# A change to a kernel

A Trainium2 kernel in Tile. Each change is traced through the code before it is run; then its result is given, and at the end why.

## The inputs

From the reference program:

~~~python
D_MODEL = 1024
BATCH = 1
SEQ = 512
DEPTH = 1
CHUNK = 64
Q_BLOCK = 128
N_MEM = 256
HEAD_DIM = 64
A_HEADS = 4
A_QK_DIM = HEAD_DIM
A_V_DIM = 2 * HEAD_DIM
B_HEADS = 8
B_DIM = HEAD_DIM
B_LEFT_CHUNKS = 8
B_BAND = B_LEFT_CHUNKS + 1
REL_CLIP = 128
C_HEADS = 4
C_DIM = 128
D_FF = 2816
ROPE_THETA = 10000.0
EPS = 1e-6
NEG = -1e30
N_BRANCH = 3
A_Q = A_HEADS * 2 * A_QK_DIM
A_V = A_HEADS * A_V_DIM
B_W = B_HEADS * B_DIM
C_W = C_HEADS * C_DIM
BRANCH_W = 512
IN_COLS = 2 * A_Q + A_V + 3 * B_W + C_W
_first_inputs = first_inputs
_narrow_inputs = first_inputs
MEM_LEN = 256
NSA_HEADS = 16
NSA_KV_GROUPS = 4
NSA_HPG = NSA_HEADS // NSA_KV_GROUPS
CMP_LEN = 32
CMP_STRIDE = 16
CMP_HIDDEN = 256
SEL_BLOCK = 64
SEL_TOPK = 8
WINDOW = 512
ROPE_THETA_2 = 500000.0
ROPE_DIM = HEAD_DIM // 4
RNN_WIDTH = D_MODEL
RNN_BLOCKS = 16
RNN_BLOCK_DIM = RNN_WIDTH // RNN_BLOCKS
CONV_WIDTH = 4
RGLRU_C = 8.0
XATTN_HEADS = 4
XATTN_WIDTH = XATTN_HEADS * HEAD_DIM
D_FF_2 = 4 * D_MODEL
def setup_inputs(seed=0):
    out = dict(first_inputs(seed))
    for name, value in second_inputs(seed + 1).items():
        if name != "x":
            out[name + "_2"] = value
    return out
def setup_inputs(seed=0):
    import zlib
    import numpy as np
    out = dict(_drawn_inputs(seed))
    spreads = {}
    factors = {'mem_2': 8.0,
     'g_mix_2': 8.0,
     'w_in_2': 8.0,
     'cmp_pos_k_2': 8.0,
     'cmp_pos_v_2': 64.0,
     'w_cmp_k1_2': 8.0,
     'w_cmp_k2_2': 8.0,
     'w_cmp_v1_2': 8.0,
     'w_cmp_v2_2': 8.0,
     'conv_w_2': 64.0,
     'conv_b_2': 64.0,
     'w_rg_a_2': 64.0,
     'b_rg_a_2': 64.0,
     'w_rg_i_2': 64.0,
     'b_rg_i_2': 64.0,
     'rg_lambda_2': 64.0,
     'g_mem_2': 8.0,
     'w_mem_kv_2': 8.0,
     'w_xo_2': 8.0,
     'w_o_2': 8.0,
     'g_mlp_2': 64.0,
     'g_final_2': 8.062,
     'w_up_2': 6.456,
     'w_down_2': 5.896}
    for name, (base, spread) in spreads.items():
        noise = np.random.default_rng([zlib.crc32(name.encode()), seed]).standard_normal(out[name].shape)
        drawn = base * np.exp(spread * noise) if base else spread * noise
        out[name] = __import__('jax').numpy.asarray(drawn.astype(out[name].dtype))
    for name, factor in factors.items():
        out[name] = (out[name] * factor).astype(out[name].dtype)
    return out
~~~

## The kernel

This version passes the check below. Parts that the changes do not touch are left out, as marked.

~~~python
import math
from contextlib import ExitStack
import numpy as np
import concourse.bass as bass
import concourse.tile as tile
from concourse import mybir
F32 = mybir.dt.float32
F32R = mybir.dt.float32r
I32 = mybir.dt.int32
AF = mybir.ActivationFunctionType
ALU = mybir.AluOpType
AX = mybir.AxisListType
P = 128
T = 512
D = 1024
KD = D // P
# ... lines 17 to 35 left out
    out, at = {}, 0
# ... lines 37 to 40 left out
COL_AT, N_COLS = offsets(COLS)
CST_AT, N_CST = offsets(CSTS)
class Kern:
    def __init__(self, ctx, tc, A, out):
        self.tc, self.nc, self.A, self.out = tc, tc.nc, A, out
        pool = lambda name, bufs, **k: ctx.enter_context(tc.tile_pool(name=name, bufs=bufs, **k))
        self.cp = pool("cp", 1)
        self.wp = pool("wp", 3)
# ... lines 49 to 54 left out
    def nm(self, s):
        self.uid += 1
        return f"{s}_{self.uid}"
    def scope(self, psum, **pools):
        ctx = ExitStack()
        for name, bufs in zip(("ps_acc", "ps_s", "ps_t", "ps_o"), psum):
            setattr(self, name, ctx.enter_context(
                self.tc.tile_pool(name=self.nm(name), bufs=bufs, space=bass.MemoryType.PSUM)) if bufs else None)
        for name, bufs in pools.items():
            setattr(self, name, ctx.enter_context(self.tc.tile_pool(name=self.nm(name), bufs=bufs)))
        return ctx
    def ux(self, dt=F32):
        return self.xp.tile([P, T], dt, tag="ux", name=self.nm("ux"))
    def u(self, shape=(P, T), dt=F32):
        return self.up.tile(list(shape), dt, tag="u", name=self.nm("u"))
    def tmp(self, shape=(P, T), dt=F32):
        return self.tp.tile(list(shape), dt, tag="tmp", name=self.nm("tmp"))
    def e_tile(self):
        return self.ep.tile([P, T], F32, tag="e", name=self.nm("e"))
    def small(self, n, dt=F32, tag="sm"):
        return self.sp.tile([P, n], dt, tag=f"{tag}{n}", name=self.nm(f"{tag}{n}"))
    def acc(self):
        return self.ps_acc.tile([P, T], F32, tag="acc", name=self.nm("acc"))
    def pst(self):
        return self.ps_t.tile([P, T], F32, tag="pt", name=self.nm("pt"))
    def pss(self):
        return self.ps_s.tile([P, T], F32, tag="ps", name=self.nm("ps"))
    def pso(self):
        return self.ps_o.tile([P, T], F32, tag="po", name=self.nm("po"))
    def col(self, name, i=0, n=1):
        at, _ = COL_AT[name]
        return self.cols[:, at + i:at + i + n]
    def cst(self, name, i=0, n=None):
        at, m = CST_AT[name]
        return self.csts[:, at + i:at + i + (m if n is None else n)]
    def mm3(self, out, ah, al, bh, bl, start, stop):
        mm = self.nc.tensor.matmul
        mm(out, al, bh, start=start, stop=False)
        mm(out, ah, bl, start=False, stop=False)
        mm(out, ah, bh, start=False, stop=stop)
    def split(self, hi, lo, src):
        self.nc.scalar.copy(hi, src)
        self.nc.vector.tensor_tensor(lo, src, hi.bitcast(F32), ALU.subtract)
    def split_scaled(self, hi, lo, src, scale):
        self.nc.scalar.activation(hi, src, AF.Copy, scale=scale)
        self.nc.vector.scalar_tensor_tensor(lo, src, scale, hi.bitcast(F32), ALU.mult, ALU.subtract)
    def transpose(self, out, in_):
        self.nc.tensor.transpose(out, in_, self.ident[:in_.shape[0], :in_.shape[0]])
    def rsqrt(self, v, n):
        V = self.nc.vector
# ... lines 105 to 109 left out
        for _ in range(3):
# ... lines 111 to 114 left out
    def wload(self, src, n=1024):
        raw = self.wp.tile([P, n], F32, tag="raw", name=self.nm("raw"))
        hi = self.wp.tile([P, n], F32R, tag="whi", name=self.nm("whi"))
        lo = self.wp.tile([P, n], F32R, tag="wlo", name=self.nm("wlo"))
        self.nc.sync.dma_start(raw, src)
        self.split(hi, lo, raw)
        return hi, lo
    def fm(self, src, xh, xl, m=P, ps=None, start=True, stop=True):
        kt = len(xh)
        wh, wl = self.wload(src, kt * m)
        n = xh[0].shape[-1]
        ps = self.acc() if ps is None else ps
        for k in range(kt):
            self.mm3(ps[:m, :n], wh[:, k * m:(k + 1) * m], wl[:, k * m:(k + 1) * m], xh[k], xl[k],
# ... lines 129 to 143 stand in the diff
    def norm_start(self, n=T):
        s = self.Norm()
        s.n, s.S, s.S2, s.xh, s.xl = n, None, None, [], []
        return s
    def sumsq(self, acc, x):
        sq = self.tmp((P, x.shape[-1]))
        self.nc.scalar.activation(sq, x, AF.Square)
        if acc is None:
            return sq
        s2 = self.tp.tile([P, x.shape[-1]], F32, tag="ssq", name=self.nm("ssq"), bufs=2)
        self.nc.vector.tensor_tensor(s2, acc, sq, ALU.add)
# ... lines 155 to 162 left out
        ps = self.pst()
# ... lines 164 to 168 left out
    def rs_of(self, sums, dim, n):
        v = self.small(n)
        self.nc.vector.tensor_scalar(v, sums, 1.0 / dim, EPS, ALU.mult, ALU.add)
        return self.rsqrt(v, n)
    def broadcast(self, rs, n=T):
        ps = self.pst()
# ... lines 175 to 182 left out
        s.rsP = self.rs_of(self.tok_sums(s.S, s.n), D, s.n // P)
# ... lines 184 to 186 left out
        nc, A = self.nc, self.A
# ... lines 188 to 199 left out
    def consts_1(self):
        nc, A = self.nc, self.A
        V = nc.vector
        g = self.b1.tile([P, 4, 64], F32, name="a_gain")
        for i, nmn in enumerate(("a_q_norm", "a_k_norm")):
            src = A[nmn]
            nc.scalar.dma_start(g[:, 2 * i, :], bass.AP(tensor=src.tensor, offset=src.offset, ap=[[0, P], [1, 64]]))
            for j in range(2):
                nc.scalar.dma_start(g[:, 2 * i + 1, 32 * j:32 * j + 32],
                                    bass.AP(tensor=src.tensor, offset=src.offset + 32 * (1 - j), ap=[[0, P], [1, 32]]))
# ... lines 210 to 220 stand in the diff
        V.tensor_tensor(pr, self.cols[:, al:al + 4:2], self.cols[:, al + 1:al + 4:2], ALU.mult)
        ps = self.pst()
        nc.tensor.matmul(ps[:, 0:2], self.ones[:64, :], pr[:64, :], start=True, stop=True)
        ex = self.small(2)
# ... lines 225 to 228 left out
        V.tensor_scalar(self.nlam, self.nlam, -lam_init, None, ALU.add)
        self.qg = self.cp.tile([P, 2], F32, name="qg")
        V.tensor_scalar(self.qg[:, 0:1], self.col("b_q_norm"), 0.125, None, ALU.mult)
        V.tensor_scalar(self.qg[:, 1:2], self.col("c_q_norm"), 128 ** -0.5, None, ALU.mult)
    def swiglu(self, s, gu, down, after):
        nc, V, A = self.nc, self.nc.vector, self.A
        for gi, (j0, nj) in enumerate(FF_GROUPS):
            hh, hl = [], []
            for j in range(j0, j0 + nj):
                pg = self.fm(A[gu][j, 0], s.xh, s.xl)
# ... lines 239 to 248 left out
            for m in range(KD):
                ps = self.fm(A[f"{down}{gi}"][m], hh, hl)
                V.scalar_tensor_tensor(self.x[m], ps, 0.5, self.x[m], ALU.mult, ALU.add)
                if gi == len(FF_GROUPS) - 1:
                    after(m)
    def spill(self, tiles, name):
        d = self.dp.tile([len(tiles), P, T], F32, tag=name, name=self.nm(name))
        for i, t in enumerate(tiles):
            self.nc.scalar.dma_start(d[i], t)
        return d
    def reload(self, d, n, alloc):
        out = []
        for i in range(n):
            t = alloc()
# ... lines 263 to 309 stand in the diff
                src = ps[:, j * 256:(j + 1) * 256].rearrange("p (h d) -> p h d", d=dim)
# ... lines 311 to 332 stand in the diff
        e = self.e_tile()
        self.nc.vector.tensor_tensor_reduce(e[:, :k], src, mask, 1.0, -3e38, ALU.add, ALU.max, m)
# ... lines 335 to 346 stand in the diff
            for qt in range(4):
                K = (qt + 1) * P
                q = slice(qt * P, (qt + 1) * P)
                m, nm, l, r = self.small(2), self.small(2), self.small(2), self.small(2)
                es = []
                for c in range(2):
                    ps = self.pss()
                    rows = slice(64 * c, 64 * c + 64)
                    self.mm3(ps[:, :K], qh[rows, q], ql[rows, q], kh[rows, :K], kl[rows, :K], True, True)
                    es.append(self.soft(ps[:, :K], mask[:, T - K:], nm[:, c:c + 1], m[:, c:c + 1], l[:, c:c + 1], K))
                V.reciprocal(r, l)
                w = self.small(1)
# ... lines 359 to 361 left out
                V.scalar_tensor_tensor(a[:, :K], es[1][:, :K], w, a[:, :K], ALU.mult, ALU.add)
                pt = self.pst()
                for b in range(qt + 1):
                    self.transpose(pt[:, b * P:(b + 1) * P], a[:, b * P:(b + 1) * P])
                ah = self.pp.tile([P, 1024], F32R, tag="pTh", name=self.nm("pTh"))
# ... lines 367 to 373 stand in the diff
                nc.scalar.activation(sq, o[:, q], AF.Square, scale=st[:, qt:qt + 1], accum_out=ss[:, qt:qt + 1])
            f = self.rs_of(ss, P, 4)
            V.tensor_tensor(f, f, st[:, 0:4], ALU.mult)
            V.tensor_scalar(f, f, 1.0 - (0.8 - 0.6 * math.exp(-0.3 * 0)), None, ALU.mult)
            on = self.tmp()
            V.tensor_tensor(on.rearrange("p (t d) -> p t d", t=4), o.rearrange("p (t d) -> p t d", t=4),
                            f.unsqueeze(2).to_broadcast([P, 4, P]), ALU.mult)
            pt = self.pst()
            for qt in range(4):
                self.transpose(pt[:, qt * P:(qt + 1) * P], on[:, qt * P:(qt + 1) * P])
# ... lines 384 to 397 stand in the diff
                ph = self.pp.tile([P, 1024], F32R, tag="pTh", name=self.nm("pTh"))
                pl = self.pp.tile([P, 1024], F32R, tag="pTl", name=self.nm("pTl"))
                ph3 = ph.rearrange("p (b q) -> p b q", b=4)
                pl3 = pl.rearrange("p (b q) -> p b q", b=4)
                for j in range(2):
                    qt = 2 * hf + j
                    K = (qt + 1) * P
                    q = slice(qt * P, (qt + 1) * P)
                    m, nm, l = self.small(1), self.small(1), self.small(1)
                    ps = self.pss()
                    self.mm3(ps[:, :K], qh[rows, q], ql[rows, q], kh[rows, :K], kl[rows, :K], True, True)
                    e = self.soft(ps[:, :K], bm[:, T - K:], nm, m, l, K)
                    V.reciprocal(l, l)
                    V.tensor_scalar(e[:, :K], e[:, :K], l, None, ALU.mult)
                    pt = self.pst()
                    for b in range(qt + 1):
                        self.transpose(pt[:, b * P:(b + 1) * P], e[:, b * P:(b + 1) * P])
                    pt3 = pt.rearrange("p (b q) -> p b q", b=4)
                    self.split(ph3[:, :qt + 1, j * P:(j + 1) * P], pl3[:, :qt + 1, j * P:(j + 1) * P], pt3[:, :qt + 1, :])
                nb = 2 * hf + 2
# ... lines 418 to 424 stand in the diff
            nc.scalar.copy(low[0:64, :], o[64:128, :])
            if h % 2 == 0:
                t = self.op.tile([P, T], F32, tag="ot", name=self.nm("ot"))
# ... lines 428 to 438 stand in the diff
                for j in range(2):
                    q = slice((2 * hf + j) * P, (2 * hf + j + 1) * P)
# ... lines 441 to 447 stand in the diff
            nc.scalar.copy(t, o)
            nc.scalar.dma_start(od[h], t)
    def mem_operand(self, name, gain):
        nc, V = self.nc, self.nc.vector
        xs, S = [], None
        for m in range(KD // 2):
            t = self.zp.tile([P, T], F32, tag="z", name=self.nm("z"))
            nc.scalar.dma_start(t.rearrange("p (k n) -> p k n", k=2), self.A[name][:, 2 * m:2 * m + 2, :])
            xs.append(t)
            S = self.sumsq(S, t)
        S2 = self.bp.tile([P, 256], F32, tag="ssqm", name=self.nm("ssqm"), bufs=1)
        V.tensor_tensor(S2, S[:, :256], S[:, 256:], ALU.add)
        rsB = self.broadcast(self.rs_of(self.tok_sums(S2, 256), D, 2), 256)
        xh, xl = [], []
        for m in range(KD // 2):
            h, l = self.u(dt=F32R), self.u(dt=F32R)
            for j in range(2):
                s = slice(j * 256, (j + 1) * 256)
                V.scalar_tensor_tensor(xs[m][:, s], xs[m][:, s], self.col(gain, 2 * m + j), rsB, ALU.mult, ALU.mult)
            self.split(h, l, xs[m])
            for j in range(2):
                s = slice(j * 256, (j + 1) * 256)
                xh.append(h[:, s])
                xl.append(l[:, s])
        return xh, xl
# ... lines 473 to 479 stand in the diff
            ol.append(l)
        for m in range(KD):
            pg = self.fm(A["w_gate"][n * KD + m], s.xh, s.xl)
            g = self.tmp()
            V.tensor_tensor(g, pg, s.rsB, ALU.mult)
            nc.scalar.activation(g, g, AF.Sigmoid, bias=self.col("b_gate", n * KD + m))
            pb = self.fm(A["w_branch"][n, m], oh, ol)
            if n == 0:
                y = self.ux()
                V.tensor_tensor(y, pb, g, ALU.mult)
                self.y.append(y)
            else:
                V.tensor_tensor(g, pb, g, ALU.mult)
                V.tensor_tensor(self.y[m], self.y[m], g, ALU.add)
    def mix_1(self, s, after):
        nc, V, A = self.nc, self.nc.vector, self.A
# ... lines 496 to 519 stand in the diff
    def out_proj(self, w, xd, after):
        V = self.nc.vector
        yh, yl = [], []
        for y in self.y:
            h, l = self.u(dt=F32R), self.u(dt=F32R)
            self.split(h, l, y)
            yh.append(h)
            yl.append(l)
        self.x = self.reload(xd, KD, self.ux)
        for m in range(KD):
# ... lines 530 to 532 left out
    def consts_2(self):
        nc, V = self.nc, self.nc.vector
        G = nc.gpsimd
# ... lines 536 to 538 left out
        nc.scalar.activation(e, a, AF.Exp, scale=-1.0)
# ... lines 540 to 555 left out
    def partial_rope(self, z, heads, c, s):
        V = self.nc.vector
        p = z.shape[0]
        z3 = z.rearrange("p (h d) -> p h d", d=64)
        b = self.bp.tile([P, 128], F32, tag="pr_b", name=self.nm("pr_b"), bufs=2)
        b3 = b[:p, :heads * 16].rearrange("p (h d) -> p h d", d=16)
        for j in range(2):
            V.tensor_tensor(b3[:, :, 8 * j:8 * j + 8], z3[:, :, 8 - 8 * j:16 - 8 * j],
                            s[:p, 8 * j:8 * j + 8].unsqueeze(1).to_broadcast([p, heads, 8]), ALU.mult)
        V.tensor_tensor(z3[:, :, 0:16], z3[:, :, 0:16], c[:p].unsqueeze(1).to_broadcast([p, heads, 16]), ALU.mult)
# ... lines 566 to 589 stand in the diff
                for gg in range(2):
                    rows = slice(64 * gg, 64 * gg + 64)
# ... lines 592 to 598 stand in the diff
        sw, _ = COL_AT[pos + "_sw"]
        Z = []
        for i in range(4):
            z = self.u()
            Z.append(z)
        for f in range(2):
            ps = self.fm(A[wkv][f], s.xh, s.xl)
            kv = self.tmp()
            V.tensor_tensor(kv, ps, s.rsB, ALU.mult)
            for gg in range(2):
                g = 2 * f + gg
                rows = slice(64 * gg, 64 * gg + 64)
                src = kv[rows, :].rearrange("p (n l) -> p l n", l=16)
                top, bot = (pn, sw) if gg == 0 else (sw, pn)
                for i in range(4):
                    ls = slice(4 * i, 4 * i + 4)
                    z3 = Z[i].rearrange("p (l n) -> p l n", l=4)
# ... lines 616 to 622 left out
        ps = self.acc()
        for c in range(4):
            zh, zl = self.u(dt=F32R), self.u(dt=F32R)
            self.split(zh, zl, Z[c])
            wh, wl = self.wload(A[w1][c])
# ... lines 628 to 633 left out
        pt = self.pst()
        for j in range(2):
            self.transpose(pt[:, j * P:(j + 1) * P], hid[:, j * P:(j + 1) * P])
        hh, hl = self.tmp((P, 256), F32R), self.tmp((P, 256), F32R)
        self.split(hh, hl, pt[:, :256])
        wh, wl = self.wload(A[w2], 128)
        ps = self.acc()
# ... lines 641 to 644 left out
    def nsa_prep(self, s):
        nc, V, A = self.nc, self.nc.vector, self.A
        kc = self.compress(s, "w_kc", "w_cmp_k1_2", "w_cmp_k2_2", "cmp_pos_k_2")
        z = self.bp.tile([P, P], F32, tag="kc", name=self.nm("kc"), bufs=1)
# ... lines 649 to 651 left out
        pt = self.pst()
# ... lines 653 to 655 left out
        vc = self.compress(s, "w_vc", "w_cmp_v1_2", "w_cmp_v2_2", "cmp_pos_v_2")
        vz = self.cp.tile([32, 4, 64], F32, name="vz")
        for g in range(4):
            nc.scalar.copy(vz[:, g, :], vc[32 * g:32 * g + 32, :])
        self.vc = self.cp.tile([32, 4, 2, 64], F32R, name="vc")
        self.split(self.vc[:, :, 0, :], self.vc[:, :, 1, :], vz)
        ps = self.fm(A["w_ng"], s.xh, s.xl, m=48)
        g48 = self.tmp()
        V.tensor_tensor(g48[:48, :], ps[:48, :], s.rsB[:48, :], ALU.mult)
        nc.scalar.activation(g48[:48, :], g48[:48, :], AF.Sigmoid)
        pt = self.pst()
        for t in range(4):
            self.transpose(pt[:, t * 48:(t + 1) * 48], g48[:48, t * P:(t + 1) * P])
        self.gates = self.cp.tile([P, 4, 16, 3], F32, name="gates")
# ... lines 670 to 683 stand in the diff
        g = 2 * f + gg
        rows = slice(64 * gg, 64 * gg + 64)
        (ksh, ksl), (kwh, kwl) = kT
        mask = self.cst("mask_a")
        yn = [self.yp.tile([P, T], F32, tag="yn", name=self.nm("yn")) for _ in range(2)]
        for qt in range(4):
            K = (qt + 1) * P
            q = slice(qt * P, (qt + 1) * P)
            o = self.pso()
            sc = self.bp.tile([P, 4, 32], F32, tag="sc", name=self.nm("sc"), bufs=2)
            for hp in range(2):
                m, nm, l = (self.small(4) for _ in range(3))
                es = []
                for j in range(2):
                    i = 2 * hp + j
                    qh, ql = (t[rows, q] for t in qT[i])
# ... lines 700 to 728 left out
                for b in range(2):
# ... lines 730 to 733 left out
                    for j in range(2):
                        x = es[2 * j + b]
                        V.tensor_scalar(x[:, :K], x[:, :K], l[:, 2 * j + b:2 * j + b + 1], None, ALU.mult)
                        pt = self.pst()
# ... lines 738 to 756 left out
            pt = self.pst()
            for i in range(4):
                self.transpose(pt[:32, i * P:(i + 1) * P], sc[:, i, :])
            ch = self.bp.tile([32, T], F32R, tag="ch", name=self.nm("ch"), bufs=1)
            cl = self.bp.tile([32, T], F32R, tag="cl", name=self.nm("cl"), bufs=1)
            self.split(ch, cl, pt[:32, :])
            v = self.vc[:, g].rearrange("p s d -> p (s d)")
            mm(o, v, cl, start=False, stop=False)
            mm(o, v, ch, start=False, stop=True)
            low = self.tmp()
            nc.scalar.copy(low[0:64, :], o[64:128, :])
            for i in range(4):
                s = slice(i * P, (i + 1) * P)
# ... lines 770 to 782 stand in the diff
        for k in range(1, 4):
# ... lines 784 to 789 stand in the diff
            pg = self.acc()
# ... lines 791 to 799 stand in the diff
        nc.scalar.activation(r, r, AF.Tanh, scale=self.nc8[:, m:m + 1])
        a2 = xc
        G.tensor_tensor(a2, a, a, ALU.mult)
# ... lines 803 to 816 stand in the diff
        return self.fp.tile([P, T], F32R, tag="hid", name=self.nm("hid"), bufs=20)
    def rt(self, tag, dt=F32):
        return self.bp.tile([P, T], dt, tag=tag, name=self.nm(tag))
    def merge(self, s, i, g):
        pm = self.fm(self.A["w_mg"][i], s.xh, s.xl)
        self.nc.vector.tensor_tensor(g, pm, s.rsB, ALU.mult)
        self.nc.scalar.activation(g, g, AF.Sigmoid)
        return g
    def cross(self, s):
# ... lines 826 to 842 stand in the diff
            qx = self.tmp()
            V.scalar_tensor_tensor(qx, ps, 0.125, s.rsB, ALU.mult, ALU.mult)
            qh, ql = self.u(dt=F32R), self.u(dt=F32R)
            self.split(qh, ql, qx)
            kh, kl = kT[f]
            ox = self.rt("ox")
            for j2 in range(2):
                h = 2 * f + j2
                rows = slice(64 * j2, 64 * j2 + 64)
# ... lines 852 to 870 left out
        V, A = self.nc.vector, self.A
# ... lines 872 to 882 left out
    def mem_soft(self, ps):
        nc, V = self.nc, self.nc.vector
        nm, l = self.small(2), self.small(2)
# ... lines 886 to 891 left out
        pt = self.pst()
        for j in range(2):
            s = slice(j * 256, (j + 1) * 256)
            V.tensor_scalar(e[:, s], e[:, s], l[:, j:j + 1], None, ALU.mult)
            for b in range(2):
                self.transpose(pt[:, b * 256 + j * P:b * 256 + (j + 1) * P], e[:, j * 256 + b * P:j * 256 + (b + 1) * P])
        ph = self.pp.tile([P, 1024], F32R, tag="pTh", name=self.nm("pTh"))
        pl = self.pp.tile([P, 1024], F32R, tag="pTl", name=self.nm("pTl"))
        self.split(ph[:, :T], pl[:, :T], pt)
# ... lines 901 to 912 stand in the diff
                kT, vt = self.nsa_kv(s, f)
                sets[f] = (self.nsa_q(s, f), kT, vt)
            def group(f, gg):
                yn[f] += self.nsa_group(f, gg, *sets[f])
            def gate(f):
                for m in range(4 * f, 4 * f + 4):
                    g = self.merge(s, m, self.tmp())
                    V.tensor_tensor(g, g, yn[f][m - 4 * f], ALU.mult)
                    V.tensor_tensor(self.y[m], self.y[m], g, ALU.add)
# ... lines 922 to 931 left out
    def mlp(self, s, after):
        nc, V, A = self.nc, self.nc.vector, self.A
        for gi, (j0, nj) in enumerate(MLP_GROUPS):
            hh, hl = [], []
# ... lines 936 to 944 left out
            for m in range(KD):
                ps = self.fm(A[f"w_down{gi}"][m], hh, hl)
                V.tensor_tensor(self.x[m], ps, self.x[m], ALU.add)
                if gi == len(MLP_GROUPS) - 1:
                    after(m)
    def run(self):
        nc, V = self.nc, self.nc.vector
        s2, s3, s4, s5 = (self.norm_start() for _ in range(4))
        with self.scope((6, 0, 2, 0), fp=1):
            self.setup()
            s = self.norm_start()
            for m in range(KD):
                self.norm_part(s, self.x[m], self.col("ffn1_norm", m))
# ... lines 958 to 964 stand in the diff
        gg = self.cp.tile([P, KD], F32, name="gg")
        V.tensor_tensor(gg, self.col("final_norm", 0, KD), self.col("g_mix_2", 0, KD), ALU.mult)
        def after(m):
            self.norm_part(s4, self.x[m], gg[:, m:m + 1])
            xg = self.tmp()
            nc.scalar.activation(xg, self.x[m], AF.Copy, scale=self.col("final_norm", m))
            s4.S2 = self.sumsq2(s4.S2, xg)
        with self.scope((6, 0, 2, 0), fp=1):
            self.swiglu(s3, "w_gu2", "w_d2_", after)
            rs1 = self.rs_of(self.tok_sums(s4.S), D, 4)
# ... lines 975 to 978 left out
            s4.rsP = self.cp.tile([P, 4], F32, name="rsP4")
# ... lines 980 to 989 left out
        with self.scope((6, 0, 2, 0), fp=1):
# ... lines 991 to 998 left out
        V = self.nc.vector
# ... lines 1000 to 1008 left out
def cst_array():
    c = np.zeros((P, N_CST), np.float32)
    def put(name, v):
        at, n = CST_AT[name]
# ... lines 1013 to 1030 left out
    half = 32
# ... lines 1032 to 1036 left out
    inv = (np.float32(1.0) / np.power(np.float64(500000.0), e).astype(np.float32)).astype(np.float32)
# ... lines 1038 to 1040 left out
    co, si = rope(np.tile(16 * np.arange(32) + 31, 4), inv)
    put("cos_c", co)
    put("sin_c", si)
    return c
def fm_chunks(w, m=P):
    k, n = w.shape
# ... lines 1047 to 1053 stand in the diff
    A["xT"] = g("x")[0].T.reshape(KD, P, T).transpose(1, 0, 2)
    A["memT"] = g("mem")[0].T.reshape(KD, P, 256).transpose(1, 0, 2)
    A["mem2T"] = g("mem_2")[0].T.reshape(KD, P, 256).transpose(1, 0, 2)
    for i in (1, 2):
        wg, wu, wd = (g(f"ffn{i}_{n}")[0] for n in ("wg", "wu", "wd"))
        A[f"w_gu{i}"] = np.stack([fm_chunks(wg), fm_chunks(wu)], 1)
# ... lines 1060 to 1068 stand in the diff
    A["w_out"] = fm_chunks(g("w_out")[0])
    widths = (1024, 256, 256, 256, 256, 256, 256, 48, 1024, 1024, 256, 3072)
    (q, kc, vc, ks, vs, kw, vw, ng, xr, gr, qx, mg) = np.split(g("w_in_2")[0], np.cumsum(widths)[:-1], axis=1)
    q = q.reshape(D, 2, 2, 4, 64).transpose(0, 1, 3, 2, 4).reshape(D, 1024)
    A["w_q"] = tm_chunks(q)
    A["w_kv"] = tm_chunks(np.concatenate([w[:, P * f:P * f + P] for f in range(2) for w in (ks, kw, vs, vw)], 1))
    A["w_kc"], A["w_vc"] = fm_chunks(kc), fm_chunks(vc)
    A["w_ng"] = fm_chunks(ng, 48)[0]
    A["w_xr"], A["w_gr"], A["w_qx"], A["w_mg"] = fm_chunks(xr), fm_chunks(gr), fm_chunks(qx), fm_chunks(mg)
    for n in ("w_cmp_k1_2", "w_cmp_v1_2"):
        A[n] = g(n)[0].reshape(2, 4, 4, 64, 256).transpose(1, 0, 3, 2, 4).reshape(4, P, 4 * 256)
    for n in ("w_cmp_k2_2", "w_cmp_v2_2"):
        A[n] = fm_chunks(g(n)[0], 64)[0]
    rg = np.zeros((KD, P, 2, P), np.float32)
    for i, n in enumerate(("w_rg_a_2", "w_rg_i_2")):
        w = g(n)[0].reshape(KD, 2, 64, 64)
# ... lines 1085 to 1091 stand in the diff
    for j, (a, n) in enumerate(MLP_GROUPS):
        A[f"w_down{j}"] = fm_chunks(g("w_down_2")[0][a * P:(a + n) * P])
    rel = np.arange(P)[:, None] + (T - P) - np.arange(T)[None, :]
    A["relb"] = g("b_rel_bias")[0][:, np.clip(rel, -P, P) + P]
    A["a_q_norm"], A["a_k_norm"] = g("a_q_norm")[0], g("a_k_norm")[0]
    cols = np.zeros((P, N_COLS), np.float32)
    for n, k in COLS:
        if n.startswith("cmp_pos"):
            sw = n.endswith("_sw")
            v = g(n[:-3] if sw else n)[0].reshape(2, 16, 64)
# ... lines 1102 to 1109 left out
        at, _ = COL_AT[n]
# ... lines 1111 to 1127 left out
~~~

## The check

Each version is built for the chip and then run in the instruction-level simulator with its race detector on. The run must end, and the outputs must be finite and agree with the reference within bounds. A version can fail by a data race, a semaphore race, a deadlock, NaN or inf, wrong values, a read of memory that it has not written, or a refusal by the build. The simulator fills memory that was never written with NaN and refuses most reads of bytes that still belong to an earlier tile. Tile gives a tile its slot at its first write; tiles of one tag take their slots in the order in which the code first writes them, while other ready work may be reordered; a deadlock over slots is found when the kernel is built. The race detector takes semaphore waits and drains, with what follows from them, as order. Queue order serves between TensorE's matmuls and transposes, except in the row-tile case below; on another engine it does not order a compute instruction's write after an earlier compute instruction's read, whatever the distance. It also counts as data races, when nothing orders them, two engines on one PSUM bank and 32-partition quadrant, reads included; two matmuls from different row tiles of one tiling mode into one bank and quadrant; and two Pool instructions in which different Q7 cores both read or both write the same 16 partitions, the cores being counted from each operand's start partition. A wait on an engine's compute instruction covers its earlier compute instructions. Most reads of SBUF or PSUM bytes last written under another tensor's name are refused, padding included.

## Change 1, to the kernel above

~~~diff
--- before.py
+++ after.py
@@ -129,15 +129,16 @@
                      start and k == 0, stop and k == kt - 1)
         return ps
     def tmaj(self, src, xh, xl, toks):
-        pss = [self.acc() for _ in range(toks)]
-        for c in range(4):
+        pss = [self.acc() for _ in range(toks // 2)]
+        for c in range(2):
             wh, wl = self.wload(src[c])
             for t in range(toks):
-                for j in range(2):
-                    k = 2 * c + j
+                for j in range(4):
+                    k = 4 * c + j
                     s = slice(t * P, (t + 1) * P)
-                    self.mm3(pss[t], xh[k][:, s], xl[k][:, s], wh[:, j * T:(j + 1) * T],
-                             wl[:, j * T:(j + 1) * T], k == 0, k == KD - 1)
+                    w = slice(j * 256, (j + 1) * 256)
+                    self.mm3(pss[t // 2][:, (t % 2) * 256:(t % 2 + 1) * 256], xh[k][:, s], xl[k][:, s],
+                             wh[:, w], wl[:, w], k == 0 and t % 2 == 0, k == KD - 1)
         return pss
     class Norm:
         pass
@@ -210,11 +211,11 @@
         V.tensor_scalar(g[:, 0:2, :], g[:, 0:2, :], 0.125, None, ALU.mult)
         cs = self.cst("cos_a").rearrange("p (t d) -> p t d", t=4)
         sn = self.cst("sin_a").rearrange("p (t d) -> p t d", t=4)
-        c = self.b1.tile([P, 4, 2, 64], F32, name="rope_c")
-        s = self.b1.tile([P, 4, 2, 64], F32, name="rope_s")
+        c = self.b1.tile([P, 2, 4, 64], F32, name="rope_c")
+        s = self.b1.tile([P, 2, 4, 64], F32, name="rope_s")
         for i in range(2):
-            V.tensor_tensor(c[:, :, i, :], cs, g[:, 2 * i:2 * i + 1, :].to_broadcast([P, 4, 64]), ALU.mult)
-            V.tensor_tensor(s[:, :, i, :], sn, g[:, 2 * i + 1:2 * i + 2, :].to_broadcast([P, 4, 64]), ALU.mult)
+            V.tensor_tensor(c[:, i], cs, g[:, 2 * i:2 * i + 1, :].to_broadcast([P, 4, 64]), ALU.mult)
+            V.tensor_tensor(s[:, i], sn, g[:, 2 * i + 1:2 * i + 2, :].to_broadcast([P, 4, 64]), ALU.mult)
         self.rope_a = (c, s)
         pr = self.small(2)
         al, _ = COL_AT["a_lambda"]
@@ -263,47 +264,54 @@
             self.nc.scalar.dma_start(t, d[i])
             out.append(t)
         return out
-    def group_norm(self, pss, rsP, groups, dim):
+    def z_tile(self):
+        return self.zp.tile([P, T], F32, tag="z", name=self.nm("z"))
+    def rows(self, pss, rsP):
+        zs = []
+        for i, ps in enumerate(pss):
+            z = self.z_tile()
+            if rsP is None:
+                self.nc.scalar.copy(z, ps)
+            else:
+                for j in range(2):
+                    s = slice(j * 256, (j + 1) * 256)
+                    self.nc.scalar.activation(z[:, s], ps[:, s], AF.Copy, scale=rsP[:, 2 * i + j:2 * i + j + 1])
+            zs.append(z)
+        return zs
+    def group_norm(self, pss, rsP, dim):
         nc, V = self.nc, self.nc.vector
-        n = len(pss)
-        ss = self.small(n * groups)
-        zs = []
-        for t, ps in enumerate(pss):
-            z = self.zp.tile([P, T], F32, tag="z", name=self.nm("z"))
-            if rsP is None:
-                nc.scalar.copy(z, ps)
-            else:
-                nc.scalar.activation(z, ps, AF.Copy, scale=rsP[:, t:t + 1])
+        g = T // dim
+        n = len(pss) * g
+        ss = self.small(n)
+        zs = self.rows(pss, rsP)
+        for i, z in enumerate(zs):
             sq = self.tmp()
             nc.scalar.activation(sq, z, AF.Square)
-            V.tensor_reduce(ss[:, t * groups:(t + 1) * groups], sq.rearrange("p (g d) -> p g d", g=groups),
-                            axis=AX.X, op=ALU.add)
-            zs.append(z)
-        r = self.rs_of(ss, dim, n * groups)
-        for t, z in enumerate(zs):
-            z3 = z.rearrange("p (g d) -> p g d", g=groups)
-            V.tensor_tensor(z3, z3, r[:, t * groups:(t + 1) * groups].unsqueeze(2).to_broadcast([P, groups, dim]),
-                            ALU.mult)
+            V.tensor_reduce(ss[:, i * g:(i + 1) * g], sq.rearrange("p (g d) -> p g d", g=g), axis=AX.X, op=ALU.add)
+        r = self.rs_of(ss, dim, n)
+        for i, z in enumerate(zs):
+            z3 = z.rearrange("p (g d) -> p g d", g=g)
+            V.tensor_tensor(z3, z3, r[:, i * g:(i + 1) * g].unsqueeze(2).to_broadcast([P, g, dim]), ALU.mult)
         return zs
-    def to_features(self, zs, n, scale, hi=None):
+    def to_features(self, zs, scale):
         out = []
-        toks = len(zs)
-        for f in range(n):
+        n = 2 * len(zs) * P
+        for f in range(2):
             pt = self.pst()
-            for t, z in enumerate(zs):
-                self.transpose(pt[:, t * P:(t + 1) * P], z[:, f * P:(f + 1) * P])
-            h, l = self.u((P, toks * P), F32R), self.u((P, toks * P), F32R)
-            sc = scale[f] if isinstance(scale, (list, tuple)) else scale
-            if sc is None:
-                self.split(h, l, pt[:, :toks * P])
+            for i, z in enumerate(zs):
+                for j in range(2):
+                    t = 2 * i + j
+                    self.transpose(pt[:, t * P:(t + 1) * P], z[:, j * 256 + f * P:j * 256 + (f + 1) * P])
+            h, l = self.u((P, n), F32R), self.u((P, n), F32R)
+            if scale is None:
+                self.split(h, l, pt[:, :n])
             else:
-                self.split_scaled(h, l, pt[:, :toks * P], sc)
+                self.split_scaled(h, l, pt[:, :n], scale)
             out.append((h, l))
         return out
-    def value_tiles(self, pss, rsP, heads, dim):
+    def value_tiles(self, pss, rsP, dim):
         out = []
-        for t, ps in enumerate(pss):
-            halves = []
+        for i, ps in enumerate(pss):
             for j in range(2):
                 v = self.u(dt=F32R)
                 v4 = v.rearrange("p (h s d) -> p h s d", s=2, d=dim)
@@ -311,22 +319,23 @@
                 if rsP is None:
                     self.split(v4[:, :, 0, :], v4[:, :, 1, :], src)
                 else:
+                    t = 2 * i + j
                     self.split_scaled(v4[:, :, 0, :], v4[:, :, 1, :], src, rsP[:, t:t + 1])
-                halves.append(v4)
-            out.append(halves)
+                out.append(v4)
         return out
-    def rope_rows(self, zs):
+    def rope_rows(self, zs, i):
         V, G = self.nc.vector, self.nc.gpsimd
         c, s = self.rope_a
-        for t, z in enumerate(zs):
+        for b, z in enumerate(zs):
             z5 = z.rearrange("p (w g s d) -> p w g s d", w=2, g=4, s=2)
             z4 = z.rearrange("p (w g d) -> p w g d", w=2, g=4)
             a = self.tmp()
             a5 = a.rearrange("p (w g s d) -> p w g s d", w=2, g=4, s=2)
+            t = slice(2 * b, 2 * b + 2)
             for j in range(2):
                 G.tensor_tensor(a5[:, :, :, j, :], z5[:, :, :, 1 - j, :],
-                                s[:, t, :, 32 * j:32 * j + 32].unsqueeze(2).to_broadcast([P, 2, 4, 32]), ALU.mult)
-            V.tensor_tensor(z4, z4, c[:, t].unsqueeze(2).to_broadcast([P, 2, 4, 64]), ALU.mult)
+                                s[:, i, t, 32 * j:32 * j + 32].unsqueeze(2).to_broadcast([P, 2, 4, 32]), ALU.mult)
+            V.tensor_tensor(z4, z4, c[:, i, t, :].unsqueeze(2).to_broadcast([P, 2, 4, 64]), ALU.mult)
             V.tensor_tensor(z, z, a, ALU.add)
         return zs
     def soft(self, src, mask, nm, m, l, k):
@@ -335,12 +344,12 @@
         self.nc.vector.tensor_scalar(nm, m, -1.0, None, ALU.mult)
         self.nc.scalar.activation(e[:, :k], e[:, :k], AF.Exp, bias=nm, accum_out=l)
         return e
-    def attn_a(self, half, qk, vt, od):
+    def attn_a(self, half, q2, k2, vt, od):
         nc, V = self.nc, self.nc.vector
         mask = self.cst("mask_a")
         for h in (2 * half, 2 * half + 1):
-            qh, ql = qk[h % 2]
-            kh, kl = qk[2 + h % 2]
+            qh, ql = q2[h % 2]
+            kh, kl = k2[h % 2]
             o = self.pso()
             st = self.small(4)
             ss = self.small(4)
@@ -367,7 +376,7 @@
                 al = self.pp.tile([P, 1024], F32R, tag="pTl", name=self.nm("pTl"))
                 self.split(ah[:, :K], al[:, :K], pt[:, :K])
                 for b in range(qt + 1):
-                    v = vt[b][h // 2][:, h % 2]
+                    v = vt[b][:, h % 2]
                     s = slice(b * P, (b + 1) * P)
                     self.mm3(o[:, q], ah[:, s], al[:, s], v[:, 0, :], v[:, 1, :], b == 0, b == qt)
                 sq = self.b1.tile([P, P], F32, tag="sq128", name=self.nm("sq128"), bufs=2)
@@ -384,14 +393,14 @@
             t = self.op.tile([P, T], F32, tag="ot", name=self.nm("ot"))
             nc.scalar.activation(t, pt, AF.Copy, scale=self.col("a_sub_norm"))
             nc.scalar.dma_start(od[h], t)
-    def attn_b(self, half, qk, vt, od):
+    def attn_b(self, half, q2, k2, vt, od):
         nc, V, A = self.nc, self.nc.vector, self.A
         for h in range(4 * half, 4 * half + 4):
             bm = self.b1.tile([P, T], F32, tag="bm", name=self.nm("bm"), bufs=2)
             nc.sync.dma_start(bm, A["relb"][h])
             nc.gpsimd.memset(bm[0:64, T - 64:], NEG)
-            qh, ql = qk[(h % 4) // 2]
-            kh, kl = qk[2 + (h % 4) // 2]
+            qh, ql = q2[(h % 4) // 2]
+            kh, kl = k2[(h % 4) // 2]
             rows = slice(64 * (h % 2), 64 * (h % 2) + 64)
             o = self.pso()
             for hf in range(2):
@@ -418,7 +427,7 @@
                 for b in range(nb):
                     c0 = P if b == nb - 1 else 0
                     ov = o[:, hf * 256 + c0:hf * 256 + 256]
-                    v = vt[b][h // 4][:, h % 4].rearrange("p s d -> p (s d)")
+                    v = vt[b][:, h % 4].rearrange("p s d -> p (s d)")
                     nc.tensor.matmul(ov, v, pl3[:, b, c0:256], start=b == 0, stop=False)
                     nc.tensor.matmul(ov, v, ph3[:, b, c0:256], start=False, stop=b == nb - 1)
             low = self.tmp()
@@ -428,11 +437,11 @@
             V.tensor_tensor(t[rows, :], o[0:64, :], low[0:64, :], ALU.add)
             if h % 2:
                 nc.scalar.dma_start(od[h // 2], t)
-    def attn_c(self, qT, kT, vt, od):
+    def attn_c(self, half, q2, k2, vt, od):
         nc, V = self.nc, self.nc.vector
-        for h in range(4):
-            qh, ql = qT[h]
-            kh, kl = kT[h]
+        for h in (2 * half, 2 * half + 1):
+            qh, ql = q2[h % 2]
+            kh, kl = k2[h % 2]
             o = self.pso()
             for hf in range(2):
                 ps = self.pss()
@@ -441,7 +450,7 @@
                     self.mm3(ps[:, j * 256:(j + 1) * 256], qh[:, q], ql[:, q], kh, kl, True, True)
                 ph, pl = self.mem_soft(ps)
                 for b in range(2):
-                    v = vt[b][h // 2][:, h % 2]
+                    v = vt[b][:, h % 2]
                     s = slice(b * 256, (b + 1) * 256)
                     self.mm3(o[:, hf * 256:(hf + 1) * 256], v[:, 0, :], v[:, 1, :], ph[:, s], pl[:, s], b == 0, b == 1)
             t = self.op.tile([P, T], F32, tag="ot", name=self.nm("ot"))
@@ -473,7 +482,7 @@
     def branch(self, s, n, od):
         nc, V, A = self.nc, self.nc.vector, self.A
         oh, ol = [], []
-        for t in self.reload(od, 4, lambda: self.zp.tile([P, T], F32, tag="z", name=self.nm("z"))):
+        for t in self.reload(od, 4, self.z_tile):
             h, l = self.u(dt=F32R), self.u(dt=F32R)
             self.split(h, l, t)
             oh.append(h)
@@ -496,24 +505,23 @@
         xd = self.spill(self.x, "xd")
         self.y = []
         tm = lambda i: self.tmaj(A["w_in"][i], s.xh, s.xl, 4)
+        mem = lambda i: self.tmaj(A["w_mem_kv"][i], mh, ml, 2)
         od = [self.dp.tile([4, P, T], F32, tag=f"od{n}", name=f"od{n}") for n in range(3)]
-        qk = lambda i: self.group_norm(tm(i), s.rsP, 8, 64)
-        q0 = self.to_features(self.rope_rows(qk(0)), 4, None)
-        v = self.value_tiles(tm(1), s.rsP, 4, 128)
-        self.attn_a(0, q0, v, od[0])
-        q1 = self.to_features(self.rope_rows(qk(2)), 4, None)
-        self.attn_a(1, q1, v, od[0])
-        gains = [self.qg[:, 0:1]] * 2 + [self.col("b_k_norm")] * 2
-        q0 = self.to_features(qk(3), 4, gains)
-        v = self.value_tiles(tm(4), s.rsP, 8, 64)
-        self.attn_b(0, q0, v, od[1])
-        q1 = self.to_features(qk(5), 4, gains)
-        self.attn_b(1, q1, v, od[1])
+        F, N = self.to_features, self.group_norm
+        for h in range(2):
+            q = F(self.rope_rows(N(tm(3 * h), s.rsP, 64), 0), None)
+            k = F(self.rope_rows(N(tm(3 * h + 1), s.rsP, 64), 1), None)
+            self.attn_a(h, q, k, self.value_tiles(tm(3 * h + 2), s.rsP, 128), od[0])
+        for h in range(2):
+            q = F(N(tm(6 + 3 * h), s.rsP, 64), self.qg[:, 0:1])
+            k = F(N(tm(7 + 3 * h), s.rsP, 64), self.col("b_k_norm"))
+            self.attn_b(h, q, k, self.value_tiles(tm(8 + 3 * h), s.rsP, 64), od[1])
         mh, ml = self.mem_operand("memT", "mem_norm")
-        kc = self.to_features(self.group_norm(self.tmaj(A["w_mem_kv"][0], mh, ml, 2), None, 4, 128), 4, self.col("c_k_norm"))
-        vc = self.value_tiles(self.tmaj(A["w_mem_kv"][1], mh, ml, 2), None, 4, 128)
-        qc = self.to_features(self.group_norm(tm(6), s.rsP, 4, 128), 4, self.qg[:, 1:2])
-        self.attn_c(qc, kc, vc, od[2])
+        for h in range(2):
+            k = F(N(mem(h), None, 128), self.col("c_k_norm"))
+            v = self.value_tiles(mem(2 + h), None, 128)
+            q = F(N(tm(12 + h), s.rsP, 128), self.qg[:, 1:2])
+            self.attn_c(h, q, k, v, od[2])
         for n in range(3):
             self.branch(s, n, od[n])
         self.out_proj("w_out", xd, after)
@@ -566,24 +574,19 @@
         V.tensor_tensor(z3[:, :, 0:16], z3[:, :, 0:16], b3, ALU.add)
     def rope_n(self, t):
         return self.cst("cos_n", 16 * t, 16), self.cst("sin_n", 16 * t, 16)
+    def nsa_rows(self, s, src):
+        zs = self.rows(self.tmaj(src, s.xh, s.xl, 4), s.rsP)
+        for i, z in enumerate(zs):
+            for j in range(2):
+                self.partial_rope(z[:, j * 256:(j + 1) * 256], 4, *self.rope_n(2 * i + j))
+        return zs
     def nsa_kv(self, s, f):
-        nc = self.nc
-        ks, vs = [], []
-        for t, ps in enumerate(self.tmaj(self.A["w_kv"][f], s.xh, s.xl, 4)):
-            z = self.zp.tile([P, T], F32, tag="z", name=self.nm("z"))
-            nc.scalar.activation(z[:, 0:256], ps[:, 0:256], AF.Copy, scale=s.rsP[:, t:t + 1])
-            self.partial_rope(z[:, 0:256], 4, *self.rope_n(t))
-            ks.append(z)
-            v = self.u(dt=F32R)
-            v4 = v.rearrange("p (h s d) -> p h s d", s=2, d=64)
-            self.split_scaled(v4[:, :, 0, :], v4[:, :, 1, :], ps[:, 256:].rearrange("p (h d) -> p h d", d=64),
-                              s.rsP[:, t:t + 1])
-            vs.append(v4)
+        ks = self.nsa_rows(s, self.A["w_kv"][2 * f])
         kT = []
         for b in range(2):
             pt = self.pst()
             for t in range(4):
-                self.transpose(pt[:, t * P:(t + 1) * P], ks[t][:, b * P:(b + 1) * P])
+                self.transpose(pt[:, t * P:(t + 1) * P], ks[t // 2][:, (t % 2) * 256 + b * P:(t % 2) * 256 + (b + 1) * P])
             h, l = (self.kp.tile([P, 544], F32R, tag="kT", name=self.nm("kT")) for _ in range(2))
             self.split(h[:, 32:], l[:, 32:], pt)
             if b == 0:
@@ -592,7 +595,7 @@
                     g = 2 * f + gg
                     self.split(h[rows, 0:32], l[rows, 0:32], self.kcT[rows, 32 * g:32 * g + 32])
             kT.append((h, l))
-        return kT, vs
+        return kT, self.value_tiles(self.tmaj(self.A["w_kv"][2 * f + 1], s.xh, s.xl, 4), s.rsP, 64)
     def compress(self, s, wkv, w1, w2, pos):
         nc, V, A = self.nc, self.nc.vector, self.A
         pn, _ = COL_AT[pos]
@@ -670,14 +673,10 @@
         nc.scalar.copy(self.gates, pt[:, 0:192].rearrange("p (t h b) -> p t h b", t=4, b=3))
         nc.gpsimd.tensor_copy(self.cst("mask_a", T - P, P), self.cst("tri"))
     def nsa_q(self, s, f):
-        nc, V = self.nc, self.nc.vector
-        zs = []
-        for t, ps in enumerate(self.tmaj(self.A["w_q"][f], s.xh, s.xl, 4)):
-            z = self.zp.tile([P, T], F32, tag="z", name=self.nm("z"))
-            nc.scalar.activation(z, ps, AF.Copy, scale=s.rsP[:, t:t + 1])
-            self.partial_rope(z, 8, *self.rope_n(t))
-            zs.append(z)
-        return self.to_features(zs, 4, 0.125)
+        out = []
+        for i in range(2):
+            out += self.to_features(self.nsa_rows(s, self.A["w_q"][2 * f + i]), 0.125)
+        return out
     def nsa_group(self, f, gg, qT, kT, vt):
         nc, V, A = self.nc, self.nc.vector, self.A
         mm = nc.tensor.matmul
@@ -770,13 +769,12 @@
                 r = slice(64 * (i % 2), 64 * (i % 2) + 64)
                 V.tensor_tensor(yn[i // 2][r, q], o[0:64, s], low[0:64, s], ALU.add)
         return yn
-    def rnn(self, s, m):
+    def rnn_conv(self, s, m):
         nc, V, A = self.nc, self.nc.vector, self.A
-        G = nc.gpsimd
         c = lambda n, i=0: self.col(n, i + m)
         ps = self.fm(A["w_xr"][m], s.xh, s.xl)
         xr = self.bp.tile([P, T + 3], F32, tag="xr", name=self.nm("xr"))
-        G.memset(xr[:, 0:3], 0.0)
+        nc.gpsimd.memset(xr[:, 0:3], 0.0)
         V.tensor_tensor(xr[:, 3:], ps, s.rsB, ALU.mult)
         xc = self.rt("xc")
         V.tensor_scalar(xc, xr[:, 0:T], c("conv_w_2", 0), c("conv_b_2"), ALU.mult, ALU.add)
@@ -784,6 +782,10 @@
             V.scalar_tensor_tensor(xc, xr[:, k:k + T], c("conv_w_2", 8 * k), xc, ALU.mult, ALU.add)
         h, l = self.rt("xch", F32R), self.rt("xcl", F32R)
         self.split(h, l, xc)
+        return xc, h, l
+    def rnn(self, s, m, xc, h, l):
+        nc, V, A = self.nc, self.nc.vector, self.A
+        G = nc.gpsimd
         wh, wl = self.wload(A["w_rg"][m], 256)
         gs = []
         for i, b in enumerate(("b_rg_a_2", "b_rg_i_2")):
@@ -791,9 +793,10 @@
             w = slice(i * P, (i + 1) * P)
             self.mm3(pg, wh[:, w], wl[:, w], h, l, True, True)
             t = self.rt(f"rg{i}")
-            nc.scalar.activation(t, pg, AF.Sigmoid, bias=c(b))
+            nc.scalar.activation(t, pg, AF.Sigmoid, bias=self.col(b, m))
             gs.append(t)
         r, gi = gs
+        y = self.merge(s, KD + m, self.ux())
         G.tensor_tensor(gi, gi, xc, ALU.mult)
         a = self.rt("ra")
         nc.scalar.activation(a, r, AF.Exp, scale=self.c8[:, m:m + 1])
@@ -803,14 +806,12 @@
         V.scalar_tensor_tensor(r, a2, 1.0, r, ALU.add, ALU.mult)
         nc.scalar.activation(r, r, AF.Sqrt)
         V.tensor_tensor(gi, gi, r, ALU.mult)
-        hh = r
-        V.tensor_tensor_scan(hh, a, gi, 0.0, ALU.mult, ALU.add)
+        V.tensor_tensor_scan(r, a, gi, 0.0, ALU.mult, ALU.add)
         pg = self.fm(A["w_gr"][m], s.xh, s.xl)
         g = self.tmp()
         V.tensor_tensor(g, pg, s.rsB, ALU.mult)
         nc.scalar.activation(g, g, AF.Gelu_apprx_tanh)
-        V.tensor_tensor(g, g, hh, ALU.mult)
-        y = self.merge(s, KD + m, self.ux())
+        V.tensor_tensor(g, g, r, ALU.mult)
         V.tensor_tensor(y, y, g, ALU.mult)
         return y
     def hid(self):
@@ -826,17 +827,8 @@
         nc, V, A = self.nc, self.nc.vector, self.A
         mm = nc.tensor.matmul
         mh, ml = self.mem_operand("mem2T", "g_mem_2")
-        pss = self.tmaj(A["w_mem_kv_2"], mh, ml, 2)
-        zs, vt = [], []
-        for ps in pss:
-            z = self.tmp((P, 256))
-            nc.scalar.copy(z, ps[:, 0:256])
-            zs.append(z)
-            v = self.u(dt=F32R)
-            v4 = v.rearrange("p (h s d) -> p h s d", s=2, d=64)
-            self.split(v4[:, :, 0, :], v4[:, :, 1, :], ps[:, 256:].rearrange("p (h d) -> p h d", d=64))
-            vt.append(v4)
-        kT = self.to_features(zs, 2, None)
+        kT = self.to_features(self.rows(self.tmaj(A["w_mem_kv_2"][0], mh, ml, 2), None), None)
+        vt = self.value_tiles(self.tmaj(A["w_mem_kv_2"][1], mh, ml, 2), None, 64)
         oxd = self.dp.tile([2, P, T], F32, tag="oxd", name="oxd")
         for f in range(2):
             ps = self.fm(A["w_qx"][f], s.xh, s.xl)
@@ -901,12 +893,16 @@
         return ph, pl
     def mix_2(self, s, xd, after):
         nc, V = self.nc, self.nc.vector
-        with self.scope((5, 1, 1, 1), bp=2, ep=4, pp=1, zp=4, up=18):
+        with self.scope((4, 1, 2, 1), bp=2, ep=3, pp=1, zp=4, up=18):
             self.consts_2()
-            self.y = [self.rnn(s, m) for m in range(KD)]
+            self.y = []
+            nxt = self.rnn_conv(s, 0)
+            for m in range(KD):
+                cur, nxt = nxt, self.rnn_conv(s, m + 1) if m < KD - 1 else None
+                self.y.append(self.rnn(s, m, *cur))
             self.nsa_prep(s)
             oxd = self.cross(s)
-        with self.scope((4, 1, 2, 1), bp=1, ep=6, pp=2, zp=4, kp=8, up=17, yp=4):
+        with self.scope((3, 2, 2, 1), bp=1, ep=8, pp=2, zp=4, kp=8, up=15, yp=4):
             sets = [None, None]
             yn = [[], []]
             def prep(f):
@@ -958,7 +954,7 @@
             self.norm_end(s)
             self.swiglu(s, "w_gu1", "w_d1_", lambda m: self.norm_part(s2, self.x[m], self.col("mix_norm", m)))
             self.norm_end(s2)
-        with self.scope((4, 1, 2, 1), b1=1, bp=1, ep=6, pp=2, zp=4, up=24, op=2):
+        with self.scope((3, 2, 2, 1), b1=1, bp=1, ep=6, pp=2, zp=4, up=24, op=2):
             self.consts_1()
             self.mix_1(s2, lambda m: self.norm_part(s3, self.x[m], self.col("ffn2_norm", m)))
             self.norm_end(s3)
@@ -1047,7 +1043,7 @@
     return w.reshape(k // P, P, n // m, m).transpose(2, 1, 0, 3).reshape(n // m, P, (k // P) * m)
 def tm_chunks(w):
     n = w.shape[1]
-    return w.reshape(4, 2, P, n // T, T).transpose(3, 0, 2, 1, 4).reshape(n // T, 4, P, 2 * T)
+    return w.reshape(2, 4, P, n // 256, 256).transpose(3, 0, 2, 1, 4).reshape(n // 256, 2, P, 4 * 256)
 def arrange(inp):
     g = lambda n: np.asarray(inp[n])
     A = {}
@@ -1060,9 +1056,9 @@
         for j, (a, n) in enumerate(FF_GROUPS):
             A[f"w_d{i}_{j}"] = fm_chunks(wd[a * P:(a + n) * P])
     aq, ak, av, bq, bk, bv, cq = np.split(g("w_in")[0], 7, axis=1)
-    halves = lambda q, k, i: [q[:, 256 * i:256 * i + 256], k[:, 256 * i:256 * i + 256]]
-    A["w_in"] = tm_chunks(np.concatenate(halves(aq, ak, 0) + [av] + halves(aq, ak, 1) + halves(bq, bk, 0) + [bv]
-                                         + halves(bq, bk, 1) + [cq], 1))
+    half = lambda ws, i: [w[:, 256 * i:256 * i + 256] for w in ws]
+    A["w_in"] = tm_chunks(np.concatenate(half((aq, ak, av), 0) + half((aq, ak, av), 1) + half((bq, bk, bv), 0)
+                                         + half((bq, bk, bv), 1) + [cq], 1))
     A["w_mem_kv"] = tm_chunks(g("w_mem_kv")[0])
     A["w_gate"] = fm_chunks(g("w_gate")[0])
     A["w_branch"] = np.stack([fm_chunks(w) for w in g("w_branch")[0]])
@@ -1085,7 +1081,7 @@
         for j in range(2):
             rg[:, 64 * j:64 * j + 64, i, 64 * j:64 * j + 64] = w[:, j]
     A["w_rg"] = rg.reshape(KD, P, 2 * P)
-    A["w_mem_kv_2"] = tm_chunks(g("w_mem_kv_2")[0])[0]
+    A["w_mem_kv_2"] = tm_chunks(g("w_mem_kv_2")[0])
     A["w_xo"] = fm_chunks(g("w_xo_2")[0])
     A["w_o"] = fm_chunks(g("w_o_2")[0])
     A["w_up"] = fm_chunks(g("w_up_2")[0])
~~~

### Trace

1. Hunks in order.
   - `tmaj`: two 256-column token groups per PSUM bank, two weight chunks of [P,1024].
   - `consts_1`: rope tables become [P,2,4,64].
   - `z_tile`, `rows`, `group_norm`, `to_features`, `value_tiles`, `rope_rows`: each z holds two token blocks.
   - `attn_a/b/c`: operands per half, flat `vt`.
   - `branch`: allocator renamed.
   - `mix_1`: fourteen weight blocks.
   - `nsa_rows`, `nsa_kv`, `nsa_q`: the paired layout.
   - `rnn` is split into `rnn_conv` and `rnn`; `merge` moves up.
   - `cross`: shared helpers.
   - Scopes: acc 3 or 4, `ep` 3 and 8, `up` 15.
   - `tm_chunks`, `w_in`, `w_mem_kv_2`: host layout.

2. `tmaj` flags. Does the second group in a bank start correctly? At c=0, t=0, k=0 the start flag is `k == 0 and t % 2 == 0`, true. The first matmul of `mm3` clears the bank's bits and writes columns 0:256; the remaining eleven of k=0..3 accumulate. At t=1, k=0 start is false. Columns 256:512 still have clear bits, so the first matmul overwrites and the next ones add. t=2 and t=3 do the same in the second bank. By the bits, everything adds at c=1, k=4..7, and no flag clears them again. The Trainium skill's PSUM page names this idiom: `first_mm` only on the first matmul in the bank, groups on disjoint columns. The outputs cover 128 partitions, so the rule for groups on different partitions of one quadrant is not touched. TensorE matmuls complete in program order. With `toks=2`, one bank, t=0 and 1, `xh[k]` is 256 wide and s ends at 256.

3. Weight layout. `w.reshape(2, 4, P, n // 256, 256)` makes the row (4c+j)·128+p. The transpose gives [block, c, p, j, 256], and the kernel reads `wh[:, j*256:(j+1)*256]` with `k = 4 * c + j`. c=0, j=0 gives k=0; c=1, j=3 gives k=7. It matches, and `wload` still gets 1024 columns.

4. Block numbers. `w_in` is 7·512=3584 columns, 14 blocks: aq0 ak0 av0 aq1 ak1 av1 bq0 bk0 bv0 bq1 bk1 bv1 cq0 cq1. `3*h`, `3*h+1`, `3*h+2`, then 6, 7, 8 plus 3h, then 12+h agree. `w_mem_kv` has four: k 0 and 1, v 2 and 3, as `mem(h)` and `mem(2 + h)` read. `w_kv` per f is ks, kw, vs, vw at 128 each, so block 2f is the keys and 2f+1 the values. `w_q` blocks 2f and 2f+1 give four features in the old order. `w_mem_kv_2` gives [0] keys, [1] values.

5. `rows` scales half j of bank i by `rsP[:, 2*i+j]`: i=1, j=1 is token block 3. Could ScalarE read the first half while the second group still runs in that bank? Tile serialises two engines on one bank within a tensor, so the disjoint columns do not escape it. The same covers the ScalarE and VectorE reads of `value_tiles`.

6. `group_norm`: dim 64 gives g=8, n=16; dim 128 gives g=4, n=8, or 4 for memory. z is two blocks of 256, so groups never straddle a token block. `to_features` puts `z[:, j*256+f*P ...]` at `pt[:, t*P]`, t=0..3, or 0..1 with n=256. Only `pt[:, :n]` is read, all of it written.

7. Rope. `s[:, i, t, 32j:...]` with t=slice(2b,2b+2) is [P,2,32], broadcast to [P,2,4,32]; `z5` has w as token in pair and g as the four 64-wide groups. i=0 takes the q gain, i=1 the k gain, as written by `c[:, i]`. GpSimd touches only SBUF here.

8. Value views. `v` is [P,512]; dim 128 gives h=2, dim 64 gives h=4, equal to 256/dim. `vt[b][:, h % 2]` and `vt[b][:, h % 4]` pick the head within the half. Features: `h % 2` for A and C, `(h % 4) // 2` for B. All indices stay in range. In `nsa_kv`, `ks[t // 2]` with `(t % 2) * 256 + b * P` reaches 512 at t=3, b=1.

9. RNN split. Is a removed name still used? `c` in `rnn` served `bias=c(b)`, now `self.col(b, m)`, the same column; no other use is printed. `hh` was `r`, and both uses are renamed. `rnn_conv(m+1)` precedes `rnn(m)`: xr, xc, xch and xcl have two slots at `bp=2`. At m=3, conv 4 reuses the slots of conv 2, whose last readers lie in `rnn_conv(2)` or `rnn(2)`, already issued in code order. At m=7 `nxt` is None and unused. `y` is written by `merge` before its multiply.

10. Banks: (3,2,2,1), (4,1,2,1) and (3,2,2,1) each total 8. `tmaj` holds two acc tiles; a third lets the next call begin. The next `tmaj` waits only on `rows` or `value_tiles` of the earlier one, so no cycle closes.

11. SBUF slots, `up=24` in `mix_1`. q 4, k 4, v 4 make 12 per half. For C: memory operand 8, then k 4, v 2, q 4, so 18; the second half's k and v reach 24, and its q can take slots of the first half. `out_proj` needs 16. It fits. First scope of `mix_2`, 18: memory 8, kT 4, vt 2, and the query pair 2 on top is 16. Z slots: at most four held.

12. Second scope, `up=15`. One set is vt 4 plus qT 8, 12. Two sets would be 24, which 17 could not hold either, so set 0 ends before set 1 is complete. Space: `up` falls by two 2 KiB tiles and `ep` grows by two, a net of zero.

13. Does anything else in that scope need more than 15? `out_proj` splits eight y into 16 tiles, all read by its first `fm`. In a pool of 15 the sixteenth write could never get a slot. Its call for `w_o` and the scope around it lie in left-out lines of `mix_2`, so this cannot be settled from the print. It stays an open risk of a slot deadlock, not a finding.

14. Weighing. Layout, indices, start flags, banks and operand legality all close. The riskiest new access is the second accumulation group in a shared bank, whose start is settled by `k == 0 and t % 2 == 0`. The printed lines likely lead to a pass; an open place is the 15-slot pool, which would fail at build if `out_proj` runs inside it.

Verdict before the run: it passes the check (chance of passing: 57 in 100).

### Result

The version deadlocked.

~~~text
DeadlockException: Deadlock detected!
Tile whi_3762_18852 (needed by I-18855, InstTensorCopy from kernel.py::96) is waiting for a slot of tag 'whi' of pool 'wp' (bufs=3); all of that tag's slots are held by whi_3739_18734, whi_3746_18772, whi_3754_18812.
Tile raw_3785_18971 (needed by I-18974, InstDMACopy from kernel.py::119) is waiting for a slot of tag 'raw' of pool 'wp' (bufs=3); all of that tag's slots are held by raw_3761_18851, raw_3769_18891, raw_3777_18931.
Tile u_3729_18714 (needed by I-18716, InstTensorTensor from kernel.py::97) is waiting for a slot of tag 'u' of pool 'up_2658' (bufs=15); all of that tag's slots are held by u_3714_18685, u_3715_18686, u_3716_18689, u_3717_18690, u_3718_18693, u_3719_18694, u_3720_18697, u_3721_18698, u_3722_18701, u_3723_18702, u_3724_18705, u_3725_18706, u_3726_18709, u_3727_18710, u_3728_18713.
If the tiles on a line above must be live at the same time, raise bufs= for their tag or give some of them another tag.
  line 1120, in kernel: with tile.TileContext(nc) as tc:
~~~

## Why change 1 failed

Another version passed the same check. Against the failing version:

~~~diff
--- before.py
+++ after.py
@@ -138,7 +138,7 @@
                     s = slice(t * P, (t + 1) * P)
                     w = slice(j * 256, (j + 1) * 256)
                     self.mm3(pss[t // 2][:, (t % 2) * 256:(t % 2 + 1) * 256], xh[k][:, s], xl[k][:, s],
-                             wh[:, w], wl[:, w], k == 0 and t % 2 == 0, k == KD - 1)
+                             wh[:, w], wl[:, w], k == 0 and t % 2 == 0, k == KD - 1 and t % 2 == 1)
         return pss
     class Norm:
         pass
@@ -902,7 +902,7 @@
                 self.y.append(self.rnn(s, m, *cur))
             self.nsa_prep(s)
             oxd = self.cross(s)
-        with self.scope((3, 2, 2, 1), bp=1, ep=8, pp=2, zp=4, kp=8, up=15, yp=4):
+        with self.scope((3, 2, 2, 1), bp=1, ep=8, pp=2, zp=4, kp=8, up=16, yp=4):
             sets = [None, None]
             yn = [[], []]
             def prep(f):
~~~

The second scope of `mix_2` opens `up=15`. `out_proj` runs `h, l = self.u(dt=F32R), self.u(dt=F32R)` once for each of the eight `y`: 16 tiles of tag `u`. Every following `fm` takes all of `xh` and `xl`, so none is free until the matmuls of the last `m` have read it.

The message fits. It lists the holders as `u_3714` to `u_3728`, fifteen tiles. `u_3729`, the sixteenth, is the last `l`, written by the `tensor_tensor` of `split`. Eight `ux` names from `reload` and one `raw` name then lead to `whi_3739`, the first weight tile.

The first `fm` needs the missing tile for its last k. Its weights and the next two sets therefore stay held, `whi_3762` waits for a `whi` slot, and three later `raw` tiles block `raw_3785`. These two lines follow from the first shortage.

The deciding rule, that a slot frees only after a tile's readers, is not stated in the kernel's code; the message, which counts all fifteen earlier tiles as held, bears it out. `up=16` removes the cycle and is a cure with no slack. The older kernel had `up=17`. The changed stop flag in `tmaj` has no part in a wait for slots.

On a chip. The build stops while the instructions are being ordered, so no program exists and nothing reaches a chip.

The trace in hindsight. Step 13 worked out the exact failure, "In a pool of 15 the sixteenth write could never get a slot", then left it as "an open risk", and step 14 forecast a pass.

The call is not printed, but the printed lines place it. `out_proj` allocates through `self.u`, so it needs an open `up` pool. It takes `xd` and `after`, the very parameters of `mix_2`, and it splits `self.y`, which `gate` still updates with `yn` in the second scope. The only `up` pools printed for `mix_2` are 18 and 15, and the first closes before `gate` runs. Step 13 could have been a finding.

Step 12 weighed only the attention sets, 12 tiles, and treated the drop from 17 to 15 as a matter of bytes. Step 14 named the shared PSUM bank as the riskiest access, although the 15-slot pool was a place left open. Steps 3 to 11 hold on recount, step 11 including its "`out_proj` needs 16". Step 2 did not look at the stop flag, which does not bear on this result.

To carry over. When a change lowers `bufs` for a shared tag, count the live tiles of every helper that draws on that pool, including those the diff does not touch. A set of operands reused by a whole loop of matmuls must fit in full.
